# A change to a kernel

A Trainium2 kernel in Tile for eight cores. Each change is traced through the code before it is run; then its result is given, and at the end why.

## The inputs

From the reference program:

~~~python
D_MODEL = 2048
BATCH = 1
SEQ = 256
DEPTH = 2
HEAD_DIM = 128
ROPE_DIM = HEAD_DIM // 4
ROPE_THETA = 500000.0
A_Q_HEADS = 16
A_KV_HEADS = 4
IDX_HEADS = 16
IDX_DIM = 64
IDX_ROPE_DIM = IDX_DIM // 4
TOPK_MAX = 256
B_GROUPS = ((128, 1), (512, 4), (2048, 16))
B_Q_HEADS = 16
B_KV_HEADS = 4
D_FF = 4 * D_MODEL
Q_BLOCK = 128
EPS = 1e-6
N_A = DEPTH // 2
N_B = DEPTH - N_A
A_Q_W = A_Q_HEADS * HEAD_DIM
A_KV_W = A_KV_HEADS * HEAD_DIM
A_QI_W = IDX_HEADS * IDX_DIM
A_IN_W = A_Q_W + 2 * A_KV_W + A_QI_W + IDX_DIM + IDX_HEADS
A_SPLITS = (A_Q_W, A_Q_W + A_KV_W, A_Q_W + 2 * A_KV_W, A_Q_W + 2 * A_KV_W + A_QI_W,
            A_Q_W + 2 * A_KV_W + A_QI_W + IDX_DIM)
B_Q_W = len(B_GROUPS) * B_Q_HEADS * HEAD_DIM
B_KV_W = B_KV_HEADS * HEAD_DIM
B_OUT_W = B_Q_HEADS * HEAD_DIM
kernel_name = "yoco_dsa_dilated_hybrid"
_drawn_inputs = setup_float32
def setup_float32(seed: int = 0) -> dict:
    key = jax.random.key(0)
    ks = jax.random.split(key, 13)
    def w(k, shape):
        return jax.random.normal(k, shape, jnp.float32) * (shape[-2] ** -0.5)
    def gain(k, shape):
        return 1.0 + 0.01 * jax.random.normal(k, shape, jnp.float32)
    return {
        'x': jax.random.normal(ks[0], (BATCH, SEQ, D_MODEL), jnp.float32),
        'a_attn_norm': gain(ks[1], (N_A, D_MODEL)),
        'a_w_in': w(ks[2], (N_A, D_MODEL, A_IN_W)),
        'a_w_out': w(ks[3], (N_A, A_Q_W, D_MODEL)),
        'kv_norm': gain(ks[4], (D_MODEL,)),
        'w_kv': w(ks[5], (D_MODEL, 2 * B_KV_W)),
        'b_attn_norm': gain(ks[6], (N_B, D_MODEL)),
        'b_w_q': w(ks[7], (N_B, D_MODEL, B_Q_W)),
        'b_w_out': w(ks[8], (N_B, B_OUT_W, D_MODEL)),
        'mlp_norm': gain(ks[9], (DEPTH, D_MODEL)),
        'w_up': w(ks[10], (DEPTH, D_MODEL, D_FF)),
        'w_down': w(ks[11], (DEPTH, D_FF, D_MODEL)),
        'final_norm': gain(ks[12], (D_MODEL,)),
    }
def setup_float32(seed=0):
    import zlib
    import numpy as np
    out = dict(_drawn_inputs(seed))
    spreads = {}
    factors = {'kv_norm': 24.421, 'b_attn_norm': 27.425, 'mlp_norm': 4.87, 'final_norm': 34.055}
    for name, (base, spread) in spreads.items():
        noise = np.random.default_rng([zlib.crc32(name.encode()), seed]).standard_normal(out[name].shape)
        drawn = base * np.exp(spread * noise) if base else spread * noise
        out[name] = __import__('jax').numpy.asarray(drawn.astype(out[name].dtype))
    for name, factor in factors.items():
        out[name] = (out[name] * factor).astype(out[name].dtype)
    return out
def setup_inputs():
    return {k: jnp.asarray(v).astype(jnp.bfloat16) for k, v in setup_float32(0).items()}
~~~

## The kernel

This version passes the check below. Parts that the changes do not touch are left out, as marked.

~~~python
import numpy as np
import ml_dtypes
import concourse.bass as bass
from concourse import mybir
F32 = mybir.dt.float32
F16 = mybir.dt.float16
U16 = mybir.dt.uint16
BF16 = mybir.dt.bfloat16
ACT = mybir.ActivationFunctionType
ALU = mybir.AluOpType
AX = mybir.AxisListType.X
GROUPS = [list(range(8))]
AXES = ("core_a", "core_b", "hbm")
SCALE = 128.0 ** -0.5
EPS = 1e-6
NEG = -1e30
PW = 256
def input_shard_spec():
    return {
        "a_w_out": (None, None, AXES),
        "b_w_out": (None, None, AXES),
        "w_up": (None, None, AXES),
        "w_down": (None, AXES, None),
    }
def _rope(rot):
    inv = 500000.0 ** (-np.arange(0, rot, 2, dtype=np.float64) / rot)
    ang = np.arange(256, dtype=np.float64)[:, None] * inv[None]
    c, s = np.cos(ang), np.sin(ang)
    return np.concatenate([c, c], 1), np.concatenate([-s, s], 1)
# ... lines 30 to 53 left out
def kernel(tc, ins, outs):
    nc = tc.nc
    PE = nc.tensor
    DVE = nc.vector
    SC = nc.scalar
    POOL = nc.gpsimd
# ... lines 60 to 66 left out
    with ExitStack() as st:
        cp = st.enter_context(tc.sbuf_pool(name="cp", bufs=1))
        wp = st.enter_context(tc.sbuf_pool(name="wp", bufs=1))
        lp = st.enter_context(tc.sbuf_pool(name="lp", bufs=1))
        sp = st.enter_context(tc.sbuf_pool(name="sp", bufs=1))
        ap_ = st.enter_context(tc.sbuf_pool(name="ap", bufs=2))
        pacc = st.enter_context(tc.psum_pool(name="pacc", bufs=2))
        patt = st.enter_context(tc.psum_pool(name="patt", bufs=2))
        psm = st.enter_context(tc.psum_pool(name="psm", bufs=2))
        xt = [sp.tile([128, 2048], BF16, name=f"xt{t}", tag=f"y{t}") for t in range(2)]
# ... lines 77 to 79 left out
        cbf = cp.tile([128, 512 + 1152], BF16, name="cbf")
        nc.scalar.dma_start(out=cbf[:, 0:128], in_=cbf_d[:, 0:128])
        gld = cp.tile([16, 128], BF16, name="gld")
        nc.scalar.dma_start(out=gld[:, :], in_=ins["a_attn_norm"][0].rearrange("(k p) -> k p", p=128))
        c32 = cp.tile([128, 192], F32, name="c32")
        nc.scalar.dma_start(out=c32[:], in_=c32_d[:, :])
        nc.scalar.dma_start(out=cbf[:, 128:512], in_=cbf_d[:, 128:512])
        CI = c32[:, 0:32].rearrange("p (t c) -> p t c", t=2)
        SI = c32[:, 32:64].rearrange("p (t c) -> p t c", t=2)
        CH = c32[:, 64:128].rearrange("p (t c) -> p t c", t=2)
        SH = c32[:, 128:192].rearrange("p (t c) -> p t c", t=2)
        IBF = cbf[:, 0:128]
        CAUS = [cbf[:, 128:256], cbf[:, 256:512]]
        win = ins["a_w_in"][0].rearrange("(k p) c -> p k c", p=128)
        w1 = wp.tile([128, 16, 1024], BF16, name="w1", tag="w1")
        wix, wqa, woa = w1[:, :, 0:208], w1[:, :, 208:720], w1[:, :, 720:976]
        for k0 in (0, 4, 8, 12):
# ... lines 97 to 102 left out
        for k0 in range(0, 16, 2):
# ... lines 104 to 107 left out
        xsl = cp.tile([128, 2, 256], BF16, name="xsl")
        nc.sync.dma_start(out=xsl[:], in_=ins["x"][0].rearrange("(t p) c -> p t c", p=128)[:, :, bass.ds(pid * 256, 256)])
        gld2 = cp.tile([8, 128], BF16, name="gld2")
# ... lines 111 to 116 left out
        for k0 in range(0, 16, 4):
            ks = slice(k0, k0 + 4)
            nc.sync.dma_start(out=woa[:, ks, :], in_=ins["a_w_out"][0].rearrange("(k p) c -> p k c", p=128)[:, ks, :])
        def load_up(i):
            w = wp.tile([128, 16, 1024], BF16, name="wup", tag="wup")
            src = ins["w_up"][i].rearrange("(k p) c -> p k c", p=128)
            for c0 in (0, 512):
                for k0 in range(0, 16):
                    nc.sync.dma_start(out=w[:, k0, c0 : c0 + 512], in_=src[:, k0, c0 : c0 + 512])
            return w
        def load_dn(i):
            w = wp.tile([128, 8, 2048], BF16, name="wdn", tag="wdn")
            src = ins["w_down"][i].rearrange("(k p) c -> p k c", p=128)
            for c0 in range(0, 2048, 512):
                for k0 in range(0, 8):
                    nc.sync.dma_start(out=w[:, k0, c0 : c0 + 512], in_=src[:, k0, c0 : c0 + 512])
            return w
        wup0 = load_up(0)
        wdn0 = load_dn(0)
        nc.sync.dma_start(out=cbf[:, 512:], in_=cbf_d[:, 512:])
        MB = cbf[:, 512:]
        wob = wp.tile([128, 16, 256], BF16, name="wob")
        for k0 in range(0, 16, 4):
            ks = slice(k0, k0 + 4)
            nc.sync.dma_start(out=wob[:, ks, :], in_=ins["b_w_out"][0].rearrange("(k p) c -> p k c", p=128)[:, ks, :])
        gm = cp.tile([128, 128], F32, name="gm")
        nc.sync.dma_start(out=gm[:], in_=gm_d[:, :])
        GM = gm[:, :]
        selc = cp.tile([128, 8, 128], F16, name="selc")
        nc.sync.dma_start(out=selc[:], in_=selc_d[:, :].rearrange("p (c m) -> p c m", c=8))
        gfin = cp.tile([128, 256], BF16, name="gfin")
# ... lines 148 to 150 left out
        wqb = wp.tile([128, 16, 1024], BF16, name="wqb", tag="w1")
        bq = ins["b_w_q"][0].rearrange("(k p) (g c) -> p k g c", p=128, g=3)
        for k0 in range(0, 16, 4):
            ks = slice(k0, k0 + 4)
            for g in range(3):
                nc.sync.dma_start(out=wqb[:, ks, g * 256 : (g + 1) * 256], in_=bq[:, ks, g, bass.ds(pid * 256, 256)])
        wkv = ins["w_kv"].rearrange("(k p) c -> p k c", p=128)
        for k0 in range(0, 16, 4):
            ks = slice(k0, k0 + 4)
            nc.sync.dma_start(out=wqb[:, ks, 768:896], in_=wkv[:, ks, bass.ds(kvh * 128, 128)])
            nc.sync.dma_start(out=wqb[:, ks, 896:1024], in_=wkv[:, ks, bass.ds(kvh * 128 + 512, 128)])
        bufA = [lp.tile([128, 8, 512], F16, name=f"bufA{t}") for t in range(2)]
        idxl = [lp.tile([128, 8, 128 * (t + 1)], F32, name=f"idxl{t}") for t in range(2)]
# ... lines 164 to 166 left out
        bufC = [lp.tile([128, 8, 256], F16, name=f"bufC{t}") for t in range(2)]
        bufD = [b[:, :, 256:512] for b in bufA]
# ... lines 169 to 171 left out
        hresr = [lp.tile([128, 256], F16, name=f"hresr{t}") for t in range(2)]
        bufS = [lp.tile([128, 8, 2], F16, name=f"bufS{t}") for t in range(2)]
        shared = bufA + idxl + bufC + hresr + bufS
        mh = cp.tile([128, 1], F32, name="mh")
        POOL.memset(mh[:], -0.5)
        ONEt = cp.tile([128, 128], F32, name="one")
        POOL.memset(ONEt[:], 1.0)
        ONE = ONEt[:, :]
        cc = st.enter_context(tc.collective(replica_groups=GROUPS, shared_outs=[b[:] for b in shared], sems=40))
        sems = list(cc.sems)
        ET = mybir.EngineType
        st.enter_context(tc.manual_schedule(engines={ET.PE, ET.DVE, ET.Activation}))
        def send(dst, src, **pat):
            sem = sems.pop(0)
            inc = cc.remote_dma_broadcast_einops(dst, src, remote_sem=sem, **pat)
            return lambda: cc.wait_inc(sem, inc, acquire=[dst])
        I32t = cp.tile([128, 128], F32, name="I32")
        I16t = cp.tile([128, 128], F16, name="I16")
        I32, I16 = I32t[:, :], I16t[:, :]
        pg = psm.tile([128, 16], BF16, name="pg", tag="sm")
        PE.transpose(pg[:], gld[:, :], IBF[0:16, 0:16])
        gA = cp.tile([128, 16], F32, name="gA")
# ... lines 194 to 196 left out
        hown = cp.tile([128, 2, 256], F32, name="hown")
        def rstd_of(total):
            ms = ap_.tile([128, 1], F32, name="ms")
            DVE.tensor_scalar(ms[:], total, 1.0 / 2048, EPS, ALU.mult, ALU.add)
            r = ap_.tile([128, 1], F32, name="rstd", bufs=6)
            POOL.tensor_tensor(r[:], ms[:], mh[:], ALU.pow)
            return r
        def ss_total(ssv):
            tot = ap_.tile([128, 1], F32, name="tot")
            DVE.tensor_reduce(tot[:], ssv, mybir.AxisListType.XY, ALU.add)
            return rstd_of(tot[:])
        def xk(t, k, lo):
            o = (k % 2) * 256 + lo * 128
            return bufA[t][:, k // 2, o : o + 128]
        xv = [b[:].rearrange("p a (j l c) -> p (a j) l c", j=2, l=2) for b in bufA]
        def x_quarter(t, q):
            px = (pacc if q % 2 else psm).tile([128, 4, 128], BF16, name="px", tag="acc" if q % 2 else "sm")
            for i in range(4):
                k = q * 4 + i
                PE.transpose(px[:, i, :], xt[t][:, k * 128 : k * 128 + 128], IBF)
            xg = ap_.tile([128, 4, 128], F32, name="xg", tag="zr")
            DVE.tensor_tensor(xg[:], px[:], gA[:, q * 4 : q * 4 + 4, None].to_broadcast([128, 4, 128]), ALU.mult)
            hi = xv[t][:, q * 4 : q * 4 + 4, 0, :]
            SC.activation(hi, xg[:], ACT.Copy)
            eng = DVE if q % 2 else POOL
            eng.tensor_tensor(xv[t][:, q * 4 : q * 4 + 4, 1, :], xg[:], hi, ALU.subtract)
        def x_rstd(t):
            s2 = ap_.tile([128, 2], F32, name="s2")
            for h in range(2):
                junk = ap_.tile([128, 1024], BF16, name="junk", tag="zr")
                SC.activation(junk[:], xt[t][:, h * 1024 : h * 1024 + 1024], ACT.Square, accum_out=s2[:, h : h + 1])
            return ss_total(s2[:, None, :])
        kiT = cp.tile([128, 256], F32, name="kiT")
        def idx_mm(t, pi):
            n = 0
            for q in range(4):
                for lo in range(2):
                    for k in range(q * 4, q * 4 + 4):
                        PE.matmul(pi[:], lhsT=xk(t, k, lo), rhs=wix[:, k, :], start=n == 0, stop=n == 31)
                        n += 1
                yield
        def idx_rope(t, pi):
            ix = ap_.tile([128, 256], F32, name="ix", tag="sq")
            SC.activation(ix[:, 0:192], pi[:, 0:192], ACT.Copy, scale=rstdA[t][:, 0:1])
            SC.activation(ix[:, 192:256], pi[:, 128:192], ACT.Copy, scale=rstdA[t][:, 0:1])
            w2 = ap_.tile([128, 2], F32, name="w2")
            DVE.tensor_scalar(w2[:], pi[:, bass.ds(pid * 2 + 192, 2)], rstdA[t][:, 0:1], None, ALU.mult)
            hv = ix[:].rearrange("p (h c) -> p h c", h=4)
            a = ap_.tile([128, 4, 16], F32, name="ra")
            b = ap_.tile([128, 4, 16], F32, name="rb")
            DVE.tensor_tensor(a[:], hv[:, :, 0:16], CI[:, t, None, :].to_broadcast([128, 4, 16]), ALU.mult)
            DVE.tensor_tensor(b[:, :, 0:8], hv[:, :, 8:16], SI[:, t, None, 0:8].to_broadcast([128, 4, 8]), ALU.mult)
            DVE.tensor_tensor(b[:, :, 8:16], hv[:, :, 0:8], SI[:, t, None, 8:16].to_broadcast([128, 4, 8]), ALU.mult)
            DVE.tensor_tensor(hv[:, :, 0:16], a[:], b[:], ALU.add)
            return ix, w2
        def idx_score(t, ix, w2):
            K = 128 * (t + 1)
            pk = psm.tile([128, 2, 128], F32, name="pk", tag="sm")
            PE.transpose(pk[:, 0, :], ix[:, 128:256], I32)
            PE.transpose(pk[:, 1, :], ix[:, 0:128], I32)
            qiT = ap_.tile([128, 128], F32, name="qiT", tag="rbc")
            SC.activation(kiT[:, t * 128 : t * 128 + 128], pk[:, 0, :], ACT.Copy)
            DVE.tensor_copy(qiT[:], pk[:, 1, :])
            ps = []
            for h in range(2):
                pscore = patt.tile([128, 256], F32, name="pscore", tag="att")
                PE.matmul(pscore[:, 0:K], lhsT=qiT[h * 64 : h * 64 + 64, :], rhs=kiT[h * 64 : h * 64 + 64, 0:K], start=True, stop=True)
                ps.append(pscore)
            rl = ap_.tile([128, 256], F32, name="rl", tag="peB")
            SC.activation(rl[:, 0:K], ps[1][:, 0:K], ACT.Relu)
            pa = ap_.tile([128, 256], F32, name="pa", tag="pT")
            DVE.tensor_scalar(pa[:, 0:K], ps[0][:, 0:K], 0.0, w2[:, 0:1], ALU.max, ALU.mult)
            pay = sp.tile([128, 128 * (t + 1)], F32, name=f"payi{t}", tag=f"u{t}")
            DVE.scalar_tensor_tensor(pay[:], rl[:, 0:K], w2[:, 1:2], pa[:, 0:K], ALU.mult, ALU.add)
            return send(idxl[t][:, 0:8, :].bitcast(U16), pay[:].bitcast(U16), repeat="R p c -> S p R c")
        def rope_evac(pq, nh, t, rs, dst):
            cr = ap_.tile([128, 32], F32, name="cr")
            sr = ap_.tile([128, 32], F32, name="sr")
            DVE.tensor_scalar(cr[:], CH[:, t, :], rs[:, 0:1], None, ALU.mult)
            DVE.tensor_scalar(sr[:], SH[:, t, :], rs[:, 0:1], None, ALU.mult)
            a = ap_.tile([128, nh, 32], F32, name="qa", tag=f"qa{nh}")
            b = ap_.tile([128, nh, 32], F32, name="qb", tag=f"qb{nh}")
            yield
            SC.activation(dst, pq, ACT.Copy, scale=rs[:, 0:1])
            DVE.tensor_tensor(a[:], pq[:, :, 0:32], cr[:, None, :].to_broadcast([128, nh, 32]), ALU.mult)
            yield
            DVE.tensor_tensor(b[:, :, 0:16], pq[:, :, 16:32], sr[:, None, 0:16].to_broadcast([128, nh, 16]), ALU.mult)
            yield
            DVE.tensor_tensor(b[:, :, 16:32], pq[:, :, 0:16], sr[:, None, 16:32].to_broadcast([128, nh, 16]), ALU.mult)
            yield
            DVE.tensor_tensor(dst[:, :, 0:32], a[:], b[:], ALU.add)
            yield
        def run(*gens):
            gens = list(gens)
            while gens:
                for g in list(gens):
                    if next(g, gens) is gens:
                        gens.remove(g)
        def step(g, n):
            for _ in range(n):
                next(g, None)
        qkT = cp.tile([128, 3, 256], F16, name="qkT")
        vA = cp.tile([128, 2, 128], F16, name="vA")
        def qkvA_mm(t, pq, k0, k1):
            for k in range(k0, k1):
                PE.matmul(pq[:], lhsT=xk(t, k, 0), rhs=wqa[:, k, :], start=k == 0, stop=k == 15)
        def qkvA_evac(t, pq, qk):
            yield from rope_evac(pq[:, 0:384].rearrange("p (h c) -> p h c", h=3), 3, t, rstdA[t], qk[:])
            SC.activation(vA[:, t, :], pq[:, 384:512], ACT.Copy, scale=rstdA[t][:, 0:1])
        def qkvA_tr(t, qk):
            pt = psm.tile([128, 3, 128], F16, name="pt", tag="sm")
            for h in range(3):
                PE.transpose(pt[:, h, :], qk[:, h, :], I16)
            DVE.tensor_copy(qkT[:, :, t * 128 : t * 128 + 128], pt[:])
        def idx_reduce(t):
            K = 128 * (t + 1)
            pw = psm.tile([128, 256], F32, name="pw", tag="sm")
            PE.matmul(pw[:, 0:K], lhsT=IBF, rhs=CAUS[t], start=True, stop=False)
            for r in range(8):
                PE.matmul(pw[:, 0:K], lhsT=I32, rhs=idxl[t][:, r, :], start=False, stop=r == 7)
            return pw
        def topk(t, pw):
            K = 128 * (t + 1)
            work = ap_.tile([128, 256], F32, name="work")
            for r in range(8):
                m8 = ap_.tile([128, 8], F32, name="m8")
                src = work if r else pw
                DVE.max(m8[:], src[:, 0:K])
                yield
                DVE.match_replace(work[:, 0:K], m8[:], src[:, 0:K], -3e38)
                yield
            DVE.tensor_scalar(mk[t][:, 0:K], work[:, 0:K], -2e38, NEG, ALU.is_gt, ALU.mult)
            yield
        def softmax(psc, n, nh, den, p):
            mx = ap_.tile([128, 2], F32, name="mx", bufs=4)
            DVE.tensor_reduce(mx[:, 0:nh], psc, AX, ALU.max)
            nm = ap_.tile([128, 2], F32, name="nm", bufs=4)
            DVE.tensor_scalar(nm[:, 0:nh], mx[:, 0:nh], -SCALE, None, ALU.mult)
            for h in range(nh):
                SC.activation(p[:, h, :], psc[:, h, :], ACT.Exp, bias=nm[:, h : h + 1], scale=SCALE, accum_out=den[:, h : h + 1])
        def norm_T(t, h, plist, den, ppt):
            nk = t + 1
            rd = ap_.tile([128, 1], F32, name="rd", bufs=4)
            DVE.reciprocal(rd[:], den)
            dg = ap_.tile([128, 128], F16, name="dg", bufs=4)
            DVE.tensor_scalar(dg[:], I16, rd[:, 0:1], None, ALU.mult)
            for s in range(nk):
                for i, p in enumerate(plist):
                    PE.matmul(
                        ppt[:, s, h, :], lhsT=p[:, s * 128 : s * 128 + 128], rhs=dg[:],
                        start=i == 0, stop=i == len(plist) - 1,
                    )
        def attn_av(t, ppt, v, dst):
            nk = t + 1
            pT = ap_.tile([128, 2, 2, 128], F16, name="pT")
            SC.activation(pT[:, 0:nk], ppt[:, 0:nk], ACT.Copy)
            po = psm.tile([128, 2, 128], F32, name="po", tag="sm")
            for s in range(nk):
                PE.matmul(po[:].rearrange("p h q -> p (h q)"), lhsT=v[:, s, :], rhs=pT[:, s].rearrange("p h q -> p (h q)"), start=s == 0, stop=s == nk - 1)
            o16 = sp.tile([128, 256], F16, name=f"o16_{t}", tag=f"o16_{t}")
            DVE.tensor_copy(o16[:], po[:].rearrange("p h q -> p (h q)"))
            return send(dst[:], o16[:], repeat="R p c -> S p R c")
        def attnA_scores(t):
            K = 128 * (t + 1)
            psc = patt.tile([128, 2, 256], F32, name="psA", tag="att")
            for h in range(2):
                PE.matmul(psc[:, h, 0:K], lhsT=IBF, rhs=CAUS[t], start=h == 0, stop=False, skip_group_check=True)
            for h in range(2):
                PE.matmul(
                    psc[:, h, 0:K], lhsT=qkT[:, h, t * 128 : t * 128 + 128], rhs=qkT[:, 2, 0:K],
                    start=False, stop=False, skip_group_check=True,
                )
            return psc
        def attnA_soft(t, psc):
            K = 128 * (t + 1)
            for h in range(2):
                PE.matmul(psc[:, h, 0:K], lhsT=IBF, rhs=mk[t][:, 0:K], start=False, stop=h == 1, skip_group_check=True)
            den = ap_.tile([128, 2], F32, name="den")
            pe = ap_.tile([128, 2, 256], F16, name="peA", tag="peB")
            softmax(psc[:, :, 0:K], K, 2, den, pe[:, :, 0:K])
            return pe, den
        def attnA_pT(t, pe, den):
            ppt = psm.tile([128, 2, 2, 128], F32, name="ppt", tag="sm")
            for h in range(2):
                norm_T(t, h, [pe[:, h, :]], den[:, h : h + 1], ppt)
            return ppt
        def pre_gain(t, g):
            hg = ap_.tile([128, 2, 128], F32, name="hg", bufs=2)
            for j in range(2):
                SC.activation(hg[:, j, :], hown[:, j, t * 128 : t * 128 + 128], ACT.Copy, scale=g[:, j : j + 1])
            return hg
        def add_send(t, p, g, hg, nm):
            pay = sp.tile([128, 256], F16, name=f"pay{nm}{t}", tag=f"payT{t}")
            for j in range(2):
                DVE.scalar_tensor_tensor(pay[:, j * 128 : j * 128 + 128], p[:, j, :], g[:, j : j + 1], hg[:, j, :], ALU.mult, ALU.add)
            w = send(bufB[t], pay[:], repeat="R p c -> S p R c")
            hv = hown[:, :, t * 128 : t * 128 + 128]
            DVE.tensor_tensor(hv, p[:], hv, ALU.add)
            sq = ap_.tile([128, 2, 128], F32, name="sq")
            SC.activation(sq[:], hv, ACT.Square)
            def rest():
                ps = psm.tile([128, 1], F32, name="pss", tag="sm")
                for j in range(2):
                    PE.matmul(ps[:], lhsT=sq[:, j, :], rhs=ONE[:, 0:1], start=j == 0, stop=j == 1)
                ss = sp.tile([128, 1], F32, name=f"ss{nm}{t}", tag=f"ss{t}")
                DVE.tensor_copy(ss[:], ps[:])
                return send(bufS[t][:].bitcast(U16), ss[:].bitcast(U16), repeat="R p c -> S p R c")
            return w, rest
        def out_proj(t, w, src):
            po = pacc.tile([128, 2, 128], F32, name="pout", tag="acc")
            for j in range(2):
                for k in range(16):
                    PE.matmul(
                        po[:, j, :], lhsT=w[:, k, j * 128 : j * 128 + 128],
                        rhs=src[t][:, k // 2, (k % 2) * 128 : (k % 2) * 128 + 128], start=k == 0, stop=k == 15,
                    )
            return po
        def send_kv(t):
            pay = sp.tile([128, 256], F16, name=f"payk{t}", tag=f"payk{t}")
            for j in range(2):
                hv = hown[:, j, t * 128 : t * 128 + 128]
                if j == 0:
                    SC.activation(pay[:, 0:128], hv, ACT.Copy, scale=GKV[:, 0:1])
                else:
                    DVE.tensor_scalar(pay[:, 128:256], hv, GKV[:, 1:2], None, ALU.mult)
            return send(bufK[t], pay[:], repeat="R p c -> S p R c")
        def hk(buf, t, k):
            return buf[t][:, k // 2, (k % 2) * 128 : (k % 2) * 128 + 128]
        def mlp_up(t, w, u, sw):
            rb = ap_.tile([128, 128], F32, name="rbc")
            for b in range(2):
                pz = pacc.tile([128, 4, 128], F32, name="pz", tag="acc")
                for m in range(4):
                    mm = (b * 4 + m) * 128
                    for k in range(16):
                        PE.matmul(pz[:, m, :], lhsT=w[:, k, mm : mm + 128], rhs=hk(bufB, t, k), start=k == 0, stop=k == 15)
                    if b == 0 and m == 1:
                        sw()
                        r = ss_total(bufS[t][:].bitcast(F32))
                        dgr = ap_.tile([128, 128], F32, name="dgr")
                        DVE.tensor_scalar(dgr[:], I32, r[:, 0:1], None, ALU.mult)
                    if b == 0 and m == 2:
                        pr = psm.tile([128, 128], F32, name="pr", tag="sm")
                        PE.matmul(pr[:], lhsT=ONE, rhs=dgr[:], start=True, stop=True)
                        SC.activation(rb[:], pr[:], ACT.Copy)
                zr = ap_.tile([128, 4, 128], F32, name="zr")
                DVE.scalar_tensor_tensor(zr[:], pz[:], 0.0, rb[:, None, :].to_broadcast([128, 4, 128]), ALU.max, ALU.mult)
                SC.activation(u[:, b * 4 : b * 4 + 4, :], zr[:], ACT.Square)
                yield
        def mlp_down(t, w, u, dst):
            y = sp.tile([128, 16, 128], F16, name=f"y{t}", tag=f"y{t}")
            for b in range(4):
                py = pacc.tile([128, 4, 128], F32, name="py", tag="acc")
                for m in range(4):
                    mm = (b * 4 + m) * 128
                    for k in range(8):
                        PE.matmul(py[:, m, :], lhsT=w[:, k, mm : mm + 128], rhs=u[:, k, :], start=k == 0, stop=k == 7)
                if b % 2 == 0:
                    SC.activation(y[:, b * 4 : b * 4 + 4, :], py[:], ACT.Copy)
                else:
                    DVE.tensor_copy(y[:, b * 4 : b * 4 + 4, :], py[:])
            return send(dst[:], y[:].rearrange("p (s j) t -> p s (j t)", s=8), rearrange="R p S c -> S p R c")
        def reduce_y(t, buf):
            p = psm.tile([128, 2, 128], F32, name="pred", tag="sm")
            for r in range(8):
                PE.matmul(p[:].rearrange("p j t -> p (j t)"), lhsT=I16, rhs=buf[t][:, r, 0:256], start=r == 0, stop=r == 7)
            return p
        rstdA = [None, None]
        mk = [cp.tile([128, 256], BF16, name=f"mk{t}") for t in range(2)]
        for q in range(4):
            x_quarter(0, q)
        rstdA[0] = x_rstd(0)
        pi = [pacc.tile([128, 208], F32, name=f"pi{t}", tag="acc") for t in range(2)]
        for _ in idx_mm(0, pi[0]):
            pass
        for q in range(4):
            x_quarter(1, q)
        ir0 = idx_rope(0, pi[0])
        im1 = idx_mm(1, pi[1])
        step(im1, 2)
        iw0 = idx_score(0, *ir0)
        step(im1, 2)
        rstdA[1] = x_rstd(1)
        ir1 = idx_rope(1, pi[1])
        pq = [None, None]
        pq[0] = pacc.tile([128, 512], F32, name="pq0", tag="acc")
        iw0()
        pw0 = idx_reduce(0)
        tk0 = topk(0, pw0)
        step(tk0, 2)
        iw1 = idx_score(1, *ir1)
        qkvA_mm(0, pq[0], 0, 16)
        qk = [ap_.tile([128, 3, 128], F16, name=f"qk{t}", tag="qkB") for t in range(2)]
        step(tk0, 8)
        run(tk0, qkvA_evac(0, pq[0], qk[0]))
        qkvA_tr(0, qk[0])
        psA0 = attnA_scores(0)
        iw1()
        pw1 = idx_reduce(1)
        pe0, den0 = attnA_soft(0, psA0)
        tk1 = topk(1, pw1)
        step(tk1, 3)
        ppt0 = attnA_pT(0, pe0, den0)
        pq[1] = pacc.tile([128, 512], F32, name="pq1", tag="acc")
        qkvA_mm(1, pq[1], 0, 4)
        step(tk1, 2)
        oTw0 = attn_av(0, ppt0, vA, bufC[0])
        qkvA_mm(1, pq[1], 4, 16)
        px = psm.tile([128, 2, 2, 128], BF16, name="pxo", tag="sm")
# ... lines 506 to 509 left out
        pg2 = psm.tile([128, 8], BF16, name="pg2", tag="sm")
        PE.transpose(pg2[:], gld2[:, :], IBF[0:8, 0:8])
        gT = cp.tile([128, 8], F32, name="gT")
        SC.activation(gT[:], pg2[:], ACT.Copy)
        GKV, GB, GM0, GM1 = (gT[:, a : a + 2] for a in (0, 2, 4, 6))
        hg = [pre_gain(t, GM0) for t in range(2)]
        run(tk1, qkvA_evac(1, pq[1], qk[1]))
        qkvA_tr(1, qk[1])
        psA1 = attnA_scores(1)
# ... lines 519 to 521 left out
        pe1, den1 = attnA_soft(1, psA1)
        sw0 = rest0()
        ppt1 = attnA_pT(1, pe1, den1)
        oTw1 = attn_av(1, ppt1, vA, bufC[1])
        us = [sp.tile([128, 8, 128], F16, name=f"u{t}", tag=f"u{t}") for t in range(2)]
        hw0()
        up0 = mlp_up(0, wup0, us[0], sw0)
        next(up0)
# ... lines 530 to 532 left out
        step(up0, 2)
        sw1 = rest1()
        hgb = [pre_gain(t, GB) for t in range(2)]
        yw0 = mlp_down(0, wdn0, us[0], bufD[0])
        hw1()
        step(mlp_up(1, wup0, us[1], sw1), 3)
        yw0()
        pr = reduce_y(0, bufD)
        hb0, rest = add_send(0, pr, GB, hgb[0], "b")
        hk0 = send_kv(0)
        sb0 = rest()
        yw1 = mlp_down(1, wdn0, us[1], bufD[1])
        wup1 = load_up(1)
        wdn1 = load_dn(1)
        qT = cp.tile([128, 7, 256], F16, name="qT")
        vB = cp.tile([128, 2, 128], F16, name="vB")
        def qkvB_mm(t, b, qk):
            n = 384 if b < 2 else 256
            pq = pacc.tile([128, n], F32, name="pqB", tag="acc")
            rs = rsB[t]
            for k in range(16):
                l = hk(bufB, t, k) if b < 2 else hk(bufK, t, k)
                PE.matmul(pq[:], lhsT=l, rhs=wqb[:, k, b * 384 : b * 384 + n], start=k == 0, stop=k == 15)
            nh = 3 if b < 2 else 1
            run(rope_evac(pq[:, 0 : nh * 128].rearrange("p (h c) -> p h c", h=nh), nh, t, rs, qk[:, b * 3 : b * 3 + nh, :]))
            if b == 2:
                SC.activation(vB[:, t, :], pq[:, 128:256], ACT.Copy, scale=rs[:, 0:1])
        def qkvB_tr(t, qk):
            pt = psm.tile([128, 7, 128], F16, name="ptB", tag="sm")
            for h in range(7):
                PE.transpose(pt[:, h, :], qk[:, h, :], I16)
            DVE.tensor_copy(qT[:, :, t * 128 : t * 128 + 128], pt[:])
        def attnB_scores(t, h, den):
            K = 128 * (t + 1)
            mo = t * 384
            psc = patt.tile([128, 4, 256] if t else [128, 4, 128], F32, name="psB", tag="att")
            flat = psc[:].rearrange("p g k -> p (g k)")
            for c0 in range(0, 3 * K, 512):
                c1 = min(c0 + 512, 3 * K)
                PE.matmul(flat[:, c0:c1], lhsT=IBF, rhs=MB[:, mo + c0 : mo + c1], start=True, stop=False, skip_group_check=True)
            for g in range(3):
                PE.matmul(
                    psc[:, g, :], lhsT=qT[:, g * 2 + h, t * 128 : t * 128 + 128], rhs=qT[:, 6, 0:K],
                    start=False, stop=True, skip_group_check=True,
                )
            pe = ap_.tile([128, 3, 256], F16, name="peB")
            pv = pe[:].rearrange("p g k -> p (g k)")[:, 0 : 3 * K]
            softmax(flat[:, None, 0 : 3 * K], 3 * K, 1, den[:, h : h + 1], pv[:, None, :])
            return [pv[:, g * K : (g + 1) * K] for g in range(3)]
        def attnB_pT(t, pls, den):
            ppt = psm.tile([128, 2, 2, 128], F32, name="ppt", tag="sm")
            for h in range(2):
                norm_T(t, h, pls[h], den[:, h : h + 1], ppt)
            return ppt
# ... lines 587 to 590 left out
        qk = [ap_.tile([128, 7, 128], F16, name=f"qkB{t}", tag="qkB") for t in range(2)]
        qkvB_mm(0, 0, qk[0])
        qkvB_mm(0, 1, qk[0])
        yw1()
        pr = reduce_y(1, bufD)
        hb1, rest = add_send(1, pr, GB, hgb[1], "b")
        hk1 = send_kv(1)
        hk0()
        qkvB_mm(0, 2, qk[0])
        sb1 = rest()
        qkvB_tr(0, qk[0])
        den0 = ap_.tile([128, 2], F32, name="den")
        pls0 = [attnB_scores(0, h, den0) for h in range(2)]
        ppt0 = attnB_pT(0, pls0, den0)
        oTw0 = attn_av(0, ppt0, vB, bufC[0])
        hg = [pre_gain(t, GM1) for t in range(2)]
# ... lines 607 to 609 left out
        qkvB_mm(1, 0, qk[1])
        qkvB_mm(1, 1, qk[1])
        oTw0()
        po = out_proj(0, wob, bufC)
        hw0, rest = add_send(0, po, GM1, hg[0], "m1")
        hk1()
        qkvB_mm(1, 2, qk[1])
        sw0 = rest()
        qkvB_tr(1, qk[1])
        den1 = ap_.tile([128, 2], F32, name="den")
        pls1 = [attnB_scores(1, h, den1) for h in range(2)]
        us = [sp.tile([128, 8, 128], F16, name=f"u{t}", tag=f"u{t}") for t in range(2)]
        hw0()
        up0 = mlp_up(0, wup1, us[0], sw0)
        next(up0)
        ppt1 = attnB_pT(1, pls1, den1)
        oTw1 = attn_av(1, ppt1, vB, bufC[1])
        def send_res(t):
            h16 = ap_.tile([128, 2, 128], F16, name="h16", tag="dgr")
            DVE.tensor_copy(h16[:], hown[:, :, t * 128 : t * 128 + 128])
            ph = psm.tile([128, 2, 128], F16, name="ph", tag="sm")
            for j in range(2):
                PE.transpose(ph[:, j, :], h16[:, j, :], I16)
            hs = sp.tile([128, 256], F16, name=f"hs{t}")
            SC.activation(hs[:], ph[:].rearrange("p j c -> p (j c)"), ACT.Copy)
            return send(hresr[t][:], hs[:], rearrange="R (S a) c -> S (R a) c")
        def down_tok(t):
            y = sp.tile([128, 2048], F16, name=f"yf{t}", tag=f"y{t}")
            ws = []
            for b in range(4):
                py = pacc.tile([128, 512], F32, name="pyf", tag="acc")
                for k in range(8):
                    PE.matmul(py[:], lhsT=us[t][:, k, :], rhs=wdn1[:, k, b * 512 : b * 512 + 512], start=k == 0, stop=k == 7)
                if b % 2 == 0:
                    SC.activation(y[:, b * 512 : b * 512 + 512], py[:], ACT.Copy)
                else:
                    DVE.tensor_copy(y[:, b * 512 : b * 512 + 512], py[:])
                    cs = slice(b * 512 - 512, b * 512 + 512)
                    ws.append(send(bufE[t][:, cs], y[:, cs], rearrange="R (S a) c -> S (R a) c"))
                yield ws
        def final(t, ws):
            p = psm.tile([128, 256], F32, name="pfin", tag="sm")
# ... lines 652 to 656 left out
            sq = ap_.tile([128, 256], F32, name="sqf", tag="sq")
            sp1 = ap_.tile([128, 1], F32, name="sp1")
            SC.activation(sq[:], p[:], ACT.Square, accum_out=sp1[:, 0:1])
            p1 = psm.tile([128, 1], F32, name="p1", tag="sm")
            PE.matmul(p1[:], lhsT=GM, rhs=sp1[:, 0:1], start=True, stop=True)
            r = rstd_of(p1[:])
            fo = sp.tile([128, 256], BF16, name=f"fo{t}")
            DVE.scalar_tensor_tensor(fo[:], p[:], r[:, 0:1], gfin[:], ALU.mult, ALU.mult)
            return send(bufF[t][:], fo[:].rearrange_multi_partition("(c a) j -> c a j", c=8), repeat="R c a j -> S (R a) (c j)")
        step(up0, 2)
        hr0 = send_res(0)
        dn0 = down_tok(0)
# ... lines 669 to 671 left out
        hw1, rest = add_send(1, po, GM1, hg[1], "m1")
        next(dn0)
        sw1 = rest()
        hr1 = send_res(1)
        next(dn0)
        yw0 = next(dn0)
        hw1()
        step(mlp_up(1, wup1, us[1], sw1), 3)
        dn1 = down_tok(1)
# ... lines 681 to 685 left out
        yw1 = next(dn1)
# ... lines 687 to 693 left out
~~~

## The check

Each version is built for the chip and then run in the instruction-level simulator with its race detector on. The run must end, and the outputs must be finite and agree with the reference within bounds. A version can fail by a data race, a semaphore race, a deadlock, NaN or inf, wrong values, a read of memory that it has not written, or a refusal by the build. The simulator fills memory that was never written with NaN and refuses most reads of bytes that still belong to an earlier tile. Tile gives a tile its slot at its first write; tiles of one tag take their slots in the order in which the code first writes them, while other ready work may be reordered; a deadlock over slots is found when the kernel is built. The race detector takes semaphore waits and drains, with what follows from them, as order. Queue order serves between TensorE's matmuls and transposes, except in the row-tile case below; on another engine it does not order a compute instruction's write after an earlier compute instruction's read, whatever the distance. It also counts as data races, when nothing orders them, two engines on one PSUM bank and 32-partition quadrant, reads included; two matmuls from different row tiles of one tiling mode into one bank and quadrant; and two Pool instructions in which different Q7 cores both read or both write the same 16 partitions, the cores being counted from each operand's start partition. A wait on an engine's compute instruction covers its earlier compute instructions. Most reads of SBUF or PSUM bytes last written under another tensor's name are refused, padding included.

## Change 1, to the kernel above

~~~diff
--- before.py
+++ after.py
@@ -117,28 +117,24 @@
         for k0 in range(0, 16, 4):
             ks = slice(k0, k0 + 4)
             nc.sync.dma_start(out=woa[:, ks, :], in_=ins["a_w_out"][0].rearrange("(k p) c -> p k c", p=128)[:, ks, :])
-        def load_up(i):
+        def load_up(i, n):
             w = wp.tile([128, 16, 1024], BF16, name="wup", tag="wup")
             src = ins["w_up"][i].rearrange("(k p) c -> p k c", p=128)
-            for c0 in (0, 512):
+            for c0 in range(0, 1024, n):
                 for k0 in range(0, 16):
-                    nc.sync.dma_start(out=w[:, k0, c0 : c0 + 512], in_=src[:, k0, c0 : c0 + 512])
+                    nc.sync.dma_start(out=w[:, k0, c0 : c0 + n], in_=src[:, k0, c0 : c0 + n])
             return w
-        def load_dn(i):
+        def load_dn(i, n):
             w = wp.tile([128, 8, 2048], BF16, name="wdn", tag="wdn")
             src = ins["w_down"][i].rearrange("(k p) c -> p k c", p=128)
-            for c0 in range(0, 2048, 512):
+            for c0 in range(0, 2048, n):
                 for k0 in range(0, 8):
-                    nc.sync.dma_start(out=w[:, k0, c0 : c0 + 512], in_=src[:, k0, c0 : c0 + 512])
+                    nc.sync.dma_start(out=w[:, k0, c0 : c0 + n], in_=src[:, k0, c0 : c0 + n])
             return w
-        wup0 = load_up(0)
-        wdn0 = load_dn(0)
+        wup0 = load_up(0, 512)
+        wdn0 = load_dn(0, 512)
         nc.sync.dma_start(out=cbf[:, 512:], in_=cbf_d[:, 512:])
         MB = cbf[:, 512:]
-        wob = wp.tile([128, 16, 256], BF16, name="wob")
-        for k0 in range(0, 16, 4):
-            ks = slice(k0, k0 + 4)
-            nc.sync.dma_start(out=wob[:, ks, :], in_=ins["b_w_out"][0].rearrange("(k p) c -> p k c", p=128)[:, ks, :])
         gm = cp.tile([128, 128], F32, name="gm")
         nc.sync.dma_start(out=gm[:], in_=gm_d[:, :])
         GM = gm[:, :]
@@ -150,13 +146,13 @@
             nc.sync.dma_start(out=gfin[c * 16 : (c + 1) * 16, :], in_=fsrc[c : c + 1, :].to_broadcast([16, 256]))
         wqb = wp.tile([128, 16, 1024], BF16, name="wqb", tag="w1")
         bq = ins["b_w_q"][0].rearrange("(k p) (g c) -> p k g c", p=128, g=3)
-        for k0 in range(0, 16, 4):
-            ks = slice(k0, k0 + 4)
+        wkv = ins["w_kv"].rearrange("(k p) c -> p k c", p=128)
+        for k0 in range(0, 16, 2):
+            ks = slice(k0, k0 + 2)
             for g in range(3):
                 nc.sync.dma_start(out=wqb[:, ks, g * 256 : (g + 1) * 256], in_=bq[:, ks, g, bass.ds(pid * 256, 256)])
-        wkv = ins["w_kv"].rearrange("(k p) c -> p k c", p=128)
-        for k0 in range(0, 16, 4):
-            ks = slice(k0, k0 + 4)
+        for k0 in range(0, 16, 2):
+            ks = slice(k0, k0 + 2)
             nc.sync.dma_start(out=wqb[:, ks, 768:896], in_=wkv[:, ks, bass.ds(kvh * 128, 128)])
             nc.sync.dma_start(out=wqb[:, ks, 896:1024], in_=wkv[:, ks, bass.ds(kvh * 128 + 512, 128)])
         bufA = [lp.tile([128, 8, 512], F16, name=f"bufA{t}") for t in range(2)]
@@ -209,23 +205,23 @@
             o = (k % 2) * 256 + lo * 128
             return bufA[t][:, k // 2, o : o + 128]
         xv = [b[:].rearrange("p a (j l c) -> p (a j) l c", j=2, l=2) for b in bufA]
+        wob = wp.tile([128, 16, 256], BF16, name="wob")
+        xgs = wob[:].rearrange("p a b -> p (a b)").bitcast(F32).rearrange("p (q k c) -> p q k c", q=4, k=4)
         def x_quarter(t, q):
-            px = (pacc if q % 2 else psm).tile([128, 4, 128], BF16, name="px", tag="acc" if q % 2 else "sm")
+            px = (patt if q % 2 else psm).tile([128, 4, 128], BF16, name="px", tag="att" if q % 2 else "sm")
             for i in range(4):
                 k = q * 4 + i
                 PE.transpose(px[:, i, :], xt[t][:, k * 128 : k * 128 + 128], IBF)
-            xg = ap_.tile([128, 4, 128], F32, name="xg", tag="zr")
-            DVE.tensor_tensor(xg[:], px[:], gA[:, q * 4 : q * 4 + 4, None].to_broadcast([128, 4, 128]), ALU.mult)
+            xg = xgs[:, q]
+            DVE.tensor_tensor(xg, px[:], gA[:, q * 4 : q * 4 + 4, None].to_broadcast([128, 4, 128]), ALU.mult)
             hi = xv[t][:, q * 4 : q * 4 + 4, 0, :]
-            SC.activation(hi, xg[:], ACT.Copy)
+            SC.activation(hi, xg, ACT.Copy)
             eng = DVE if q % 2 else POOL
-            eng.tensor_tensor(xv[t][:, q * 4 : q * 4 + 4, 1, :], xg[:], hi, ALU.subtract)
-        def x_rstd(t):
-            s2 = ap_.tile([128, 2], F32, name="s2")
-            for h in range(2):
-                junk = ap_.tile([128, 1024], BF16, name="junk", tag="zr")
-                SC.activation(junk[:], xt[t][:, h * 1024 : h * 1024 + 1024], ACT.Square, accum_out=s2[:, h : h + 1])
-            return ss_total(s2[:, None, :])
+            eng.tensor_tensor(xv[t][:, q * 4 : q * 4 + 4, 1, :], xg, hi, ALU.subtract)
+        s2 = [cp.tile([128, 1, 2], F32, name=f"s2_{t}") for t in range(2)]
+        def x_ss(t, h):
+            junk = ap_.tile([128, 1024], BF16, name="junk", tag="zr")
+            SC.activation(junk[:], xt[t][:, h * 1024 : h * 1024 + 1024], ACT.Square, accum_out=s2[t][:, 0, h : h + 1])
         kiT = cp.tile([128, 256], F32, name="kiT")
         def idx_mm(t, pi):
             n = 0
@@ -308,22 +304,19 @@
             for h in range(3):
                 PE.transpose(pt[:, h, :], qk[:, h, :], I16)
             DVE.tensor_copy(qkT[:, :, t * 128 : t * 128 + 128], pt[:])
-        def idx_reduce(t):
-            K = 128 * (t + 1)
-            pw = psm.tile([128, 256], F32, name="pw", tag="sm")
-            PE.matmul(pw[:, 0:K], lhsT=IBF, rhs=CAUS[t], start=True, stop=False)
-            for r in range(8):
-                PE.matmul(pw[:, 0:K], lhsT=I32, rhs=idxl[t][:, r, :], start=False, stop=r == 7)
-            return pw
-        def topk(t, pw):
+        def topk(t):
             K = 128 * (t + 1)
             work = ap_.tile([128, 256], F32, name="work")
+            for c in range(0, K, 64):
+                DVE.tensor_reduce(work[:, c : c + 64], idxl[t][:, :, c : c + 64].rearrange("p r k -> p k r"), AX, ALU.add)
+                yield
+            DVE.tensor_tensor(work[:, 0:K], work[:, 0:K], CAUS[t], ALU.add)
+            yield
             for r in range(8):
                 m8 = ap_.tile([128, 8], F32, name="m8")
-                src = work if r else pw
-                DVE.max(m8[:], src[:, 0:K])
+                DVE.max(m8[:], work[:, 0:K])
                 yield
-                DVE.match_replace(work[:, 0:K], m8[:], src[:, 0:K], -3e38)
+                DVE.match_replace(work[:, 0:K], m8[:], work[:, 0:K], -3e38)
                 yield
             DVE.tensor_scalar(mk[t][:, 0:K], work[:, 0:K], -2e38, NEG, ALU.is_gt, ALU.mult)
             yield
@@ -439,11 +432,12 @@
                         pr = psm.tile([128, 128], F32, name="pr", tag="sm")
                         PE.matmul(pr[:], lhsT=ONE, rhs=dgr[:], start=True, stop=True)
                         SC.activation(rb[:], pr[:], ACT.Copy)
-                zr = ap_.tile([128, 4, 128], F32, name="zr")
-                DVE.scalar_tensor_tensor(zr[:], pz[:], 0.0, rb[:, None, :].to_broadcast([128, 4, 128]), ALU.max, ALU.mult)
-                SC.activation(u[:, b * 4 : b * 4 + 4, :], zr[:], ACT.Square)
-                yield
-        def mlp_down(t, w, u, dst):
+                    if m == 3:
+                        zr = ap_.tile([128, 4, 128], F32, name="zr")
+                        DVE.scalar_tensor_tensor(zr[:], pz[:], 0.0, rb[:, None, :].to_broadcast([128, 4, 128]), ALU.max, ALU.mult)
+                        SC.activation(u[:, b * 4 : b * 4 + 4, :], zr[:], ACT.Square)
+                    yield
+        def mlp_down(t, w, u, dst, ret):
             y = sp.tile([128, 16, 128], F16, name=f"y{t}", tag=f"y{t}")
             for b in range(4):
                 py = pacc.tile([128, 4, 128], F32, name="py", tag="acc")
@@ -451,11 +445,16 @@
                     mm = (b * 4 + m) * 128
                     for k in range(8):
                         PE.matmul(py[:, m, :], lhsT=w[:, k, mm : mm + 128], rhs=u[:, k, :], start=k == 0, stop=k == 7)
-                if b % 2 == 0:
-                    SC.activation(y[:, b * 4 : b * 4 + 4, :], py[:], ACT.Copy)
+                yb = y[:, b * 4 : b * 4 + 4, :]
+                if b == 3:
+                    SC.activation(yb[:, 0:2], py[:, 0:2], ACT.Copy)
+                    DVE.tensor_copy(yb[:, 2:4], py[:, 2:4])
+                    ret.append(send(dst[:], y[:].rearrange("p (s j) t -> p s (j t)", s=8), rearrange="R p S c -> S p R c"))
+                elif b % 2 == 0:
+                    SC.activation(yb, py[:], ACT.Copy)
                 else:
-                    DVE.tensor_copy(y[:, b * 4 : b * 4 + 4, :], py[:])
-            return send(dst[:], y[:].rearrange("p (s j) t -> p s (j t)", s=8), rearrange="R p S c -> S p R c")
+                    DVE.tensor_copy(yb, py[:])
+                yield
         def reduce_y(t, buf):
             p = psm.tile([128, 2, 128], F32, name="pred", tag="sm")
             for r in range(8):
@@ -463,45 +462,56 @@
             return p
         rstdA = [None, None]
         mk = [cp.tile([128, 256], BF16, name=f"mk{t}") for t in range(2)]
+        pi = [pacc.tile([128, 208], F32, name=f"pi{t}", tag="acc") for t in range(2)]
+        im = [idx_mm(t, pi[t]) for t in range(2)]
+        x_ss(0, 0)
         for q in range(4):
             x_quarter(0, q)
-        rstdA[0] = x_rstd(0)
-        pi = [pacc.tile([128, 208], F32, name=f"pi{t}", tag="acc") for t in range(2)]
-        for _ in idx_mm(0, pi[0]):
-            pass
-        for q in range(4):
-            x_quarter(1, q)
+        x_ss(0, 1)
+        rstdA[0] = ss_total(s2[0][:])
+        step(im[0], 2)
+        x_quarter(1, 0)
+        x_quarter(1, 1)
+        step(im[0], 1)
+        x_quarter(1, 2)
+        step(im[0], 2)
         ir0 = idx_rope(0, pi[0])
-        im1 = idx_mm(1, pi[1])
-        step(im1, 2)
+        x_quarter(1, 3)
+        step(im[1], 2)
         iw0 = idx_score(0, *ir0)
-        step(im1, 2)
-        rstdA[1] = x_rstd(1)
+        for h in range(2):
+            x_ss(1, h)
+        rstdA[1] = ss_total(s2[1][:])
+        step(im[1], 3)
+        for k0 in range(0, 16, 4):
+            ks = slice(k0, k0 + 4)
+            nc.sync.dma_start(out=wob[:, ks, :], in_=ins["b_w_out"][0].rearrange("(k p) c -> p k c", p=128)[:, ks, :])
         ir1 = idx_rope(1, pi[1])
         pq = [None, None]
         pq[0] = pacc.tile([128, 512], F32, name="pq0", tag="acc")
+        qkvA_mm(0, pq[0], 0, 8)
         iw0()
-        pw0 = idx_reduce(0)
-        tk0 = topk(0, pw0)
-        step(tk0, 2)
+        tk0 = topk(0)
+        step(tk0, 4)
         iw1 = idx_score(1, *ir1)
-        qkvA_mm(0, pq[0], 0, 16)
+        qkvA_mm(0, pq[0], 8, 16)
         qk = [ap_.tile([128, 3, 128], F16, name=f"qk{t}", tag="qkB") for t in range(2)]
-        step(tk0, 8)
+        step(tk0, 10)
         run(tk0, qkvA_evac(0, pq[0], qk[0]))
         qkvA_tr(0, qk[0])
         psA0 = attnA_scores(0)
         iw1()
-        pw1 = idx_reduce(1)
+        tk1 = topk(1)
+        step(tk1, 1)
         pe0, den0 = attnA_soft(0, psA0)
-        tk1 = topk(1, pw1)
-        step(tk1, 3)
+        step(tk1, 2)
+        pq[1] = pacc.tile([128, 512], F32, name="pq1", tag="acc")
+        qkvA_mm(1, pq[1], 0, 8)
         ppt0 = attnA_pT(0, pe0, den0)
-        pq[1] = pacc.tile([128, 512], F32, name="pq1", tag="acc")
-        qkvA_mm(1, pq[1], 0, 4)
         step(tk1, 2)
+        qkvA_mm(1, pq[1], 8, 12)
         oTw0 = attn_av(0, ppt0, vA, bufC[0])
-        qkvA_mm(1, pq[1], 4, 16)
+        qkvA_mm(1, pq[1], 12, 16)
         px = psm.tile([128, 2, 2, 128], BF16, name="pxo", tag="sm")
         for t in range(2):
             for j in range(2):
@@ -513,37 +523,52 @@
         SC.activation(gT[:], pg2[:], ACT.Copy)
         GKV, GB, GM0, GM1 = (gT[:, a : a + 2] for a in (0, 2, 4, 6))
         hg = [pre_gain(t, GM0) for t in range(2)]
-        run(tk1, qkvA_evac(1, pq[1], qk[1]))
+        step(tk1, 4)
+        ev1 = qkvA_evac(1, pq[1], qk[1])
+        for _ in range(6):
+            step(tk1, 1)
+            step(ev1, 1)
         qkvA_tr(1, qk[1])
         psA1 = attnA_scores(1)
         oTw0()
         po = out_proj(0, woa, bufC)
         hw0, rest0 = add_send(0, po, GM0, hg[0], "m0")
-        pe1, den1 = attnA_soft(1, psA1)
+        step(tk1, 3)
         sw0 = rest0()
-        ppt1 = attnA_pT(1, pe1, den1)
-        oTw1 = attn_av(1, ppt1, vA, bufC[1])
+        step(tk1, 20)
         us = [sp.tile([128, 8, 128], F16, name=f"u{t}", tag=f"u{t}") for t in range(2)]
         hw0()
         up0 = mlp_up(0, wup0, us[0], sw0)
-        next(up0)
+        step(up0, 2)
+        pe1, den1 = attnA_soft(1, psA1)
+        step(up0, 2)
+        ppt1 = attnA_pT(1, pe1, den1)
+        step(up0, 1)
+        oTw1 = attn_av(1, ppt1, vA, bufC[1])
+        step(up0, 4)
+        yw = []
+        dn0 = mlp_down(0, wdn0, us[0], bufD[0], yw)
+        step(dn0, 1)
         oTw1()
         po = out_proj(1, woa, bufC)
         hw1, rest1 = add_send(1, po, GM0, hg[1], "m0")
-        step(up0, 2)
+        step(dn0, 1)
         sw1 = rest1()
         hgb = [pre_gain(t, GB) for t in range(2)]
-        yw0 = mlp_down(0, wdn0, us[0], bufD[0])
+        step(dn0, 3)
         hw1()
-        step(mlp_up(1, wup0, us[1], sw1), 3)
-        yw0()
+        step(mlp_up(1, wup0, us[1], sw1), 9)
+        yw[0]()
         pr = reduce_y(0, bufD)
         hb0, rest = add_send(0, pr, GB, hgb[0], "b")
+        dn1 = mlp_down(1, wdn0, us[1], bufD[1], yw)
+        step(dn1, 1)
+        sb0 = rest()
         hk0 = send_kv(0)
-        sb0 = rest()
-        yw1 = mlp_down(1, wdn0, us[1], bufD[1])
-        wup1 = load_up(1)
-        wdn1 = load_dn(1)
+        step(dn1, 4)
+        yw1 = yw[1]
+        wup1 = load_up(1, 256)
+        wdn1 = load_dn(1, 256)
         qT = cp.tile([128, 7, 256], F16, name="qT")
         vB = cp.tile([128, 2, 128], F16, name="vB")
         def qkvB_mm(t, b, qk):
@@ -551,12 +576,15 @@
             pq = pacc.tile([128, n], F32, name="pqB", tag="acc")
             rs = rsB[t]
             for k in range(16):
+                if k == 8:
+                    yield
                 l = hk(bufB, t, k) if b < 2 else hk(bufK, t, k)
                 PE.matmul(pq[:], lhsT=l, rhs=wqb[:, k, b * 384 : b * 384 + n], start=k == 0, stop=k == 15)
             nh = 3 if b < 2 else 1
             run(rope_evac(pq[:, 0 : nh * 128].rearrange("p (h c) -> p h c", h=nh), nh, t, rs, qk[:, b * 3 : b * 3 + nh, :]))
             if b == 2:
                 SC.activation(vB[:, t, :], pq[:, 128:256], ACT.Copy, scale=rs[:, 0:1])
+            yield
         def qkvB_tr(t, qk):
             pt = psm.tile([128, 7, 128], F16, name="ptB", tag="sm")
             for h in range(7):
@@ -589,31 +617,36 @@
         sb0()
         rsB[0] = ss_total(bufS[0][:].bitcast(F32))
         qk = [ap_.tile([128, 7, 128], F16, name=f"qkB{t}", tag="qkB") for t in range(2)]
-        qkvB_mm(0, 0, qk[0])
-        qkvB_mm(0, 1, qk[0])
+        g00, g01, g02 = [qkvB_mm(0, b, qk[0]) for b in range(3)]
+        g10, g11, g12 = [qkvB_mm(1, b, qk[1]) for b in range(3)]
+        step(g00, 2)
+        step(g01, 1)
         yw1()
         pr = reduce_y(1, bufD)
         hb1, rest = add_send(1, pr, GB, hgb[1], "b")
+        step(g01, 1)
+        sb1 = rest()
         hk1 = send_kv(1)
         hk0()
-        qkvB_mm(0, 2, qk[0])
-        sb1 = rest()
+        step(g02, 2)
         qkvB_tr(0, qk[0])
         den0 = ap_.tile([128, 2], F32, name="den")
         pls0 = [attnB_scores(0, h, den0) for h in range(2)]
-        ppt0 = attnB_pT(0, pls0, den0)
-        oTw0 = attn_av(0, ppt0, vB, bufC[0])
-        hg = [pre_gain(t, GM1) for t in range(2)]
         hb1()
         sb1()
         rsB[1] = ss_total(bufS[1][:].bitcast(F32))
-        qkvB_mm(1, 0, qk[1])
-        qkvB_mm(1, 1, qk[1])
+        step(g10, 1)
+        ppt0 = attnB_pT(0, pls0, den0)
+        step(g10, 1)
+        oTw0 = attn_av(0, ppt0, vB, bufC[0])
+        hg = [pre_gain(t, GM1) for t in range(2)]
+        step(g11, 2)
+        hk1()
+        step(g12, 1)
         oTw0()
         po = out_proj(0, wob, bufC)
         hw0, rest = add_send(0, po, GM1, hg[0], "m1")
-        hk1()
-        qkvB_mm(1, 2, qk[1])
+        step(g12, 1)
         sw0 = rest()
         qkvB_tr(1, qk[1])
         den1 = ap_.tile([128, 2], F32, name="den")
@@ -621,9 +654,11 @@
         us = [sp.tile([128, 8, 128], F16, name=f"u{t}", tag=f"u{t}") for t in range(2)]
         hw0()
         up0 = mlp_up(0, wup1, us[0], sw0)
-        next(up0)
+        step(up0, 3)
         ppt1 = attnB_pT(1, pls1, den1)
+        step(up0, 1)
         oTw1 = attn_av(1, ppt1, vB, bufC[1])
+        step(up0, 5)
         def send_res(t):
             h16 = ap_.tile([128, 2, 128], F16, name="h16", tag="dgr")
             DVE.tensor_copy(h16[:], hown[:, :, t * 128 : t * 128 + 128])
@@ -643,7 +678,8 @@
                 if b % 2 == 0:
                     SC.activation(y[:, b * 512 : b * 512 + 512], py[:], ACT.Copy)
                 else:
-                    DVE.tensor_copy(y[:, b * 512 : b * 512 + 512], py[:])
+                    SC.activation(y[:, b * 512 : b * 512 + 256], py[:, 0:256], ACT.Copy)
+                    DVE.tensor_copy(y[:, b * 512 + 256 : b * 512 + 512], py[:, 256:512])
                     cs = slice(b * 512 - 512, b * 512 + 512)
                     ws.append(send(bufE[t][:, cs], y[:, cs], rearrange="R (S a) c -> S (R a) c"))
                 yield ws
@@ -663,7 +699,6 @@
             fo = sp.tile([128, 256], BF16, name=f"fo{t}")
             DVE.scalar_tensor_tensor(fo[:], p[:], r[:, 0:1], gfin[:], ALU.mult, ALU.mult)
             return send(bufF[t][:], fo[:].rearrange_multi_partition("(c a) j -> c a j", c=8), repeat="R c a j -> S (R a) (c j)")
-        step(up0, 2)
         hr0 = send_res(0)
         dn0 = down_tok(0)
         next(dn0)
@@ -676,7 +711,7 @@
         next(dn0)
         yw0 = next(dn0)
         hw1()
-        step(mlp_up(1, wup1, us[1], sw1), 3)
+        step(mlp_up(1, wup1, us[1], sw1), 9)
         dn1 = down_tok(1)
         next(dn1)
         hr0()
~~~

### Trace

1. Hunks in order.
- `load_up(i, n)` and `load_dn(i, n)` take a chunk width; the `wob` loads leave their early place; `wqb` loads go by 2 k-rows.
- `wob` is created before `x_quarter`; `xgs` is its F32 view; odd `px` tiles move from `acc` to `att`; `x_rstd` becomes `x_ss` with `s2` in `cp`.
- `idx_reduce` (PE, `sm`) is removed; `topk` sums `idxl` on DVE.
- `mlp_up` yields per m; `mlp_down` becomes a generator whose last block is evacuated by two engines.
- The first-layer schedule is interleaved anew, with the `wob` DMAs after `idx_mm(1)`.
- `qkvB_mm` becomes a two-step generator; the second layer is reordered.
- `down_tok` splits odd evacuations.

2. Loads. Width 512 gives c0 = 0, 512 for `wup` and 0..1536 for `wdn`. Width 256 gives 4 and 8 column trips, the last 768:1024 and 1792:2048. All of `w` is covered. `wqb` with k0 = 0, 2, ..., 14 covers 16 rows, columns 0:768 and then 768:1024. Complete.

3. `xgs`: 16·256 bf16 = 4096, which is 2048 F32 = 4·4·128. The view is [128, 4, 4, 128] and `xgs[:, q]` is [128, 4, 128], 2 KiB. Does the later bf16 use find all bytes rewritten? The four DMAs with k0 = 0, 4, 8, 12 write every row before `out_proj(0, wob, bufC)`. It is one tile under one name, so no foreign bytes are read.

4. Is `xgs[:, 0]` reused too early? `x_quarter(1, 0)` writes what POOL's subtract of (0, 0) and the ACT copy read. Both are accesses to the tile `wob`, so Tile's history makes the DVE write wait. For q = 1 the earlier reader is DVE itself; that is a same-engine write after read on a tracked tile, the same kind as `hv[:, :, 0:16]` read and then written in `idx_rope`. The `wob` DMAs are written after all eight quarters and wait for their readers likewise. Mixed dtype tracking is already exercised by `pay[:].bitcast(U16)`.

5. Can the sync queue jam? The `wqb` loads wait for the `w1` slot until `out_proj(1, woa, bufC)`; the `wob` loads stand behind them in the code. `out_proj(1, woa, ...)` needs `woa` and `bufC`, not `wob`. `wob` is first needed in the second layer. There is no cycle.

6. `x_ss`: `s2[t][:, 0, h : h + 1]` is [128, 1]; h = 0 and 1 are both written before `ss_total(s2[t][:])`, of shape [128, 1, 2]. For t = 0, `x_ss(0, 0)` and `x_ss(0, 1)` precede `rstdA[0]`, which precedes `idx_rope(0, ...)`. Two 8-byte tiles are added; no space concern.

7. PSUM. `patt` slots are sized by `psB`, 4·256·4 = 4 KiB, two banks; two slots make 4, plus 2 for `pacc` and 2 for `psm`, 8 banks. `px` is 1 KiB and fits. `pi0` and `pi1` now hold both `acc` slots during the quarters, and no quarter uses `acc`. `pq0` takes the `pi0` slot after `idx_rope(0)`; `pq1` takes the `pi1` slot after `idx_rope(1)`. Both evacuations are written earlier.

8. `idx_mm` yields 4 times. `im[0]` gets 2+1+2 = 5 steps, `im[1]` 2+3 = 5. All 32 matmuls run before each rope. Quarter 3 of t = 1 precedes `step(im[1], 3)`, which needs it.

9. `topk`. t = 0: 2 reduces, add, 16, mask: 20 yields. t = 1: 4+1+16+1 = 22. `tk0` gets 4, 10, then `run` to the end before `attnA_soft(0)`. `tk1` gets 1+2+2+4+6+3+20 = 38, so it ends before `attnA_soft(1)`. Reduce output [128, 64] comes from [128, 64, 8] reduced over X in F32. Columns 0:64 up to K-64:K fill `work` before the add. `CAUS[0]` is 128 wide and `CAUS[1]` 256. The removed matmuls summed the same terms, so only rounding order changes; -3e38 and -2e38 still bracket the masks.

10. Could another core overwrite `idxl[t]` before DVE reads it? Where `bufB` lies is left out. For t = 1, 1+2+2 = 5 steps, all four reduces and the add, come before `attn_av(0)`'s DVE copy into `o16`. Its send waits on that copy, which covers earlier DVE work. Other cores send `bufB[0]` only after `oTw0`. So either t's `bufB` would be safe over either `idxl`. For t = 0 the chain through `mk[0]` is stronger still.

11. `mlp_up` has 8 yields: up0 2+2+1+4 = 9, others 9, second layer 3+1+5 = 9. `sw` is met at b = 0, m = 1. Evacuation at m = 3 precedes the next `pz`. Between them `ppt` and `po` use `sm`, where `pr` has been copied. `ppt1` and `pr` fit two slots, with reads written in order.

12. `mlp_down`: dn0 gets 1+1+3, dn1 1+4. At b = 3 the send is appended, so `yw[0]` exists before `yw[0]()` and `yw[1]` before `yw1 = yw[1]`. `out_proj(1)` takes the other `acc` slot after `py0`'s copy. Is ACT on `py[:, 0:2]` beside DVE on `py[:, 2:4]` a bank conflict? It is one bank and the same quadrants, which the Trainium skill's PSUM page says collide even for two reads. Tile's bank tracker serializes any same-bank pair of engines within a tensor, so DVE waits for ACT. `down_tok`'s 0:256 and 256:512 close identically, and the send of `cs` waits for both writers.

13. `ev1`: `rope_evac` yields 5 times, and the sixth step writes `vA[:, 1]`. Six steps suffice before `qkvA_tr(1)` and `attn_av(1)`.

14. Second layer. `rsB[1]` is set before `step(g10, 1)`, where the generator first reads it. g00, g01, g02, g10, g11 and g12 each get two steps; the second includes evacuation and `vB`. `hk0()` precedes g02 and `hk1()` precedes g12. While g12's `pqB` is open, `out_proj(0)` needs the other slot, g11's, already evacuated. `pls0` holds both `peB` slots until `attnB_pT(0)`, which precedes `pls1`.

15. Remote reuse. Every wait follows its own send in program order, identical on all cores, and the number of sends is unchanged. The `b` overwrite of `bufB[0]` needs all cores' `mlp_down(0)`, after their reads in `mlp_up(0)`. The `m1` overwrite needs all `o16_0`, after g00 and g01. Before `bufE` is sent, `sw0` is required, and its matmul follows g12 on every core's PE. The placing of `bufK` and `bufE` is left out.

16. Tile rotation: `hgb` follows both uses of `hg`; the GM1 pair follows `add_send(1, ..., "b")`; `u`, `y` and `payT` each wait on earlier readers and sends. No reversed first-write order was found.

17. No fault was met. The riskiest new access is `xgs` inside `wob`, closed by the DMAs into `wob[:, ks, :]` being tracked accesses of the same tile; next is the DVE read of `idxl[1]`, closed by five `tk1` steps before `attn_av(0)`. The remaining doubt is in the unseen aliases. The forecast is a pass.

Verdict before the run: it passes the check (chance of passing: 83 in 100).

### Result

The version passed the check.

## Why change 1 passed

A near version deadlocked:

~~~text
concourse.bass_interp.DeadlockException: Deadlock detected!
Tile wqb_262 (needed by I-263, InstDMACopy from kernel.py::153) is waiting for a slot of tag 'w1' of pool 'wp' (bufs=1); all of that tag's slots are held by w1_136.
Tile xgs_331 (needed by I-353, InstTensorTensor from kernel.py::215) is waiting for a slot of tag 'wob' of pool 'wp' (bufs=1); all of that tag's slots are held by wob_337.
Tile wup_1474 (needed by I-1475, InstDMACopy from kernel.py::125) is waiting for a slot of tag 'wup' (without tag= or offset=, a tile's tag is its name) of pool 'wp' (bufs=1); all of that tag's slots are held by wup_182.
[cut]
~~~

From that version to this one:

~~~diff
--- before.py
+++ after.py
@@ -206,5 +206,6 @@
             return bufA[t][:, k // 2, o : o + 128]
         xv = [b[:].rearrange("p a (j l c) -> p (a j) l c", j=2, l=2) for b in bufA]
-        xgs = wp.tile([128, 4, 4, 128], F32, name="xgs", tag="wob")
+        wob = wp.tile([128, 16, 256], BF16, name="wob")
+        xgs = wob[:].rearrange("p a b -> p (a b)").bitcast(F32).rearrange("p (q k c) -> p q k c", q=4, k=4)
         def x_quarter(t, q):
             px = (patt if q % 2 else psm).tile([128, 4, 128], BF16, name="px", tag="att" if q % 2 else "sm")
@@ -460,8 +461,4 @@
                 PE.matmul(p[:].rearrange("p j t -> p (j t)"), lhsT=I16, rhs=buf[t][:, r, 0:256], start=r == 0, stop=r == 7)
             return p
-        wob = wp.tile([128, 16, 256], BF16, name="wob")
-        for k0 in range(0, 16, 4):
-            ks = slice(k0, k0 + 4)
-            nc.sync.dma_start(out=wob[:, ks, :], in_=ins["b_w_out"][0].rearrange("(k p) c -> p k c", p=128)[:, ks, :])
         rstdA = [None, None]
         mk = [cp.tile([128, 256], BF16, name=f"mk{t}") for t in range(2)]
@@ -487,4 +484,7 @@
         rstdA[1] = ss_total(s2[1][:])
         step(im[1], 3)
+        for k0 in range(0, 16, 4):
+            ks = slice(k0, k0 + 4)
+            nc.sync.dma_start(out=wob[:, ks, :], in_=ins["b_w_out"][0].rearrange("(k p) c -> p k c", p=128)[:, ks, :])
         ir1 = idx_rope(1, pi[1])
         pq = [None, None]
~~~

The riskiest new thing is scratch space for the quarters carved from the bytes that later hold `b_w_out`. It holds because there is one tile: `wob = wp.tile([128, 16, 256], BF16, name="wob")`, with `xgs` only an F32 view of it. Its slot is taken at the first write, the multiply into `xgs[:, q]`. The four `wob` DMAs, now written after `step(im[1], 3)`, are later writes to that tile and need no second slot.

The near version had two tiles on tag `wob` in `wp` (bufs=1): `xgs` with `tag="wob"`, and `wob`, whose DMAs stood before the quarters were called. A slot goes out at first write, in the code's order, so `wob_337` came first. The message says so: `xgs_331`, needed by I-353, waits while `wob_337` holds the slot. `wob` is released only after `out_proj(1, wob, bufC)`, in the second layer, which depends on the quarters. That closes the cycle. The `wqb` and `wup` lines follow: `w1_136` and `wup_182` await readers behind the quarters.

The deciding rule, slots at first write in code order, comes from the tool's stated behaviour and matches the message.

On a chip. No chip run of this version is shown, and a pass in the simulator leaves that open.

The trace in hindsight. The forecast was right. Steps 3, 4 and 5 decided it: one name, tracked accesses, and DMAs after all eight quarters.

Step 14's claim that `out_proj(0)` takes g11's slot, already evacuated, while g12's `pqB` is open stands on a recount: g11 has both steps before g12's first. Step 9's 20 and 22 yields and 38 steps recount correctly, as do step 11's nine steps.

Step 7 is false where it says that `pi0` and `pi1` hold both `acc` slots during the quarters. A slot is taken at first write: `pi0` is first written by `step(im[0], 2)`, after the four quarters of t = 0, and `pi1` by `step(im[1], 2)`, after `x_quarter(1, 3)`. The slip is harmless, since no quarter uses `acc` any more.

Step 5 asked whether the queue could jam but did not weigh the first-write order on the `wob` tag; step 3's single tile closes that. Steps 10 and 15 rested on left-out placements of `bufB`, `bufK` and `bufE`; the pass settles those doubts for the simulator.

To carry over. When scratch borrows a later weight's space in a bufs=1 pool, check whether it is one tile or two of one tag, and if two, which is first written first and whether its release depends on the other.
